# A change to a kernel

A Trainium2 kernel in raw Bass. Each change is traced through the code before it is run; then its result is given, and at the end why.

## The inputs

From the reference program:

~~~python
D_MODEL = 1024
BATCH = 1
SEQ = 1024
DEPTH = 2
GRID_W = 64
CTX_LEN = 256
NORM_EPS = 1e-6
ROPE_BASE = 10000.0
Q_BLOCK = 128
MLA_HEADS = 6
MLA_Q_RANK = 256
MLA_KV_RANK = 128
MLA_NOPE = 64
MLA_ROPE = 32
MLA_V = 64
MLA_WIDTH = MLA_HEADS * MLA_V
MLA_SCALE = (MLA_NOPE + MLA_ROPE) ** -0.5
SWA_HEADS = 6
SWA_KV_HEADS = 2
SWA_REP = SWA_HEADS // SWA_KV_HEADS
SWA_HEAD_DIM = 64
SWA_WINDOW = 128
SWA_WIDTH = SWA_HEADS * SWA_HEAD_DIM
SWA_SCALE = SWA_HEAD_DIM ** -0.5
CONV_CH = 256
CONV_K = 3
MIX_WIDTH = MLA_WIDTH + SWA_WIDTH + CONV_CH
IN_SPLITS = (MLA_Q_RANK, MLA_KV_RANK, MLA_ROPE, SWA_WIDTH, SWA_KV_HEADS * SWA_HEAD_DIM, SWA_KV_HEADS * SWA_HEAD_DIM, CONV_CH, CONV_CH, CONV_CH)
IN_WIDTH = sum(IN_SPLITS)
N_EXPERTS = 16
EXPERT_FF = 512
EC_CAPACITY_FACTOR = 2
N_MOD = 6
DEPTH_2 = 1
CHUNK = 64
PLE_DIM = 256
ROPE_THETA = 10000.0
GLA_HEADS = 4
GLA_WIDTH = D_MODEL // 2
GLA_DK = GLA_WIDTH // 2 // GLA_HEADS
GLA_DV = GLA_WIDTH // GLA_HEADS
GLA_GATE_RANK = 16
def setup_inputs(seed=0):
    out = dict(first_inputs(seed))
    for name, value in second_inputs(seed + 1).items():
        if name != "x":
            out[name + "_2"] = value
    return out
def setup_inputs(seed=0):
    import zlib
    import numpy as np
    out = dict(_drawn_inputs(seed))
    spreads = {}
    factors = {'norm1_g': 4.116,
     'mla_q_norm_g': 8.0,
     'mla_kv_norm_g': 8.0,
     'swa_sink': 8.0,
     'norm2_g': 4.761,
     'b_a_2': 2.957,
     'lam_q2_2': 8.0,
     'lam_k2_2': 8.0,
     'norm_ple_2': 3.056}
    for name, (base, spread) in spreads.items():
        noise = np.random.default_rng([zlib.crc32(name.encode()), seed]).standard_normal(out[name].shape)
        drawn = base * np.exp(spread * noise) if base else spread * noise
        out[name] = __import__('jax').numpy.asarray(drawn.astype(out[name].dtype))
    for name, factor in factors.items():
        out[name] = (out[name] * factor).astype(out[name].dtype)
    return out
~~~

## The kernel

This version passes the check below. Parts that the changes do not touch are left out, as marked.

~~~python
from contextlib import ExitStack, contextmanager
import math
import numpy as np
import concourse.bass as bass
from concourse import mybir
F32 = mybir.dt.float32
F32R = mybir.dt.float32r
BF16 = mybir.dt.bfloat16
U32 = mybir.dt.uint32
I32 = mybir.dt.int32
ALU = mybir.AluOpType
ACT = mybir.ActivationFunctionType
AX = mybir.AxisListType
P = 128
D = 1024
KD = D // P
NCTX, NLAT = 256, 1024
NT = NCTX + NLAT
TT = NT // P
CT = NCTX // P
EPS = 1e-6
LAYERS = 2
NE, FF = 16, 512
CAP_L, CAP_C = 2 * NLAT // NE, 2 * NCTX // NE
SLOTS = CAP_L + CAP_C
MLA_H, MLA_SCALE = 6, 96 ** -0.5
SWA_H, SWA_SCALE = 6, 64 ** -0.5
GRID_W = 64
ALL = [(0, NCTX), (NCTX, 512), (NCTX + 512, 512)]
LAT = ALL[1:]
XT0 = 0
HT0 = XT0 + KD * NT
PR0 = HT0 + KD * NT
FREE0 = PR0 + 15 * NT
ARENA = 50000
SEL0 = ARENA - 160
def sl(i, n=1):
    return bass.ds(i, n)
def flat(ap):
    return ap.rearrange("p a n -> p (a n)")
class Links:
    def __init__(self, eng, sem):
        self.eng, self.sem, self.n, self.base = eng, sem, 0, 0
    def __call__(self, ins):
        self.n += 1
        ins.then_inc(self.sem, 1)
        self.eng.wait_ge(self.sem, self.base + self.n)
class Kernel:
    def __init__(self, nc, ctx, aps, columns):
        self.nc, self.a, self.v = nc, aps, columns
        dram = lambda name, *shape: nc.dram_tensor(name, shape, F32, kind="Internal").ap()
        self.parked = dram("parked", P, KD, NT)
        self.rows = dram("rows", NT, D)
        self.moe = [dram(f"moe{l}", NT, D) for l in range(LAYERS)]
        self.arena_at, self.tensors = (nc.sbuf_base + 31) // 32 * 32, {}
        ctx.enter_context(nc.sbuf_tensor("arena", [P, ARENA], F32))
        self.psum = ctx.enter_context(nc.psum_tensor("psum", [P, 8 * 512], F32))
        self.bank = [self.psum[:, 512 * b:512 * (b + 1)] for b in range(8)]
        self.pools = [[ctx.enter_context(nc.semaphore(f"stage{k}_{i}")) for i in range(44)] for k in range(2)]
        self.swdge = [[ctx.enter_context(nc.semaphore(f"rows{l}_{i}")) for i in range(7)] for l in range(LAYERS)]
        self.turn = 0
# ... lines 62 to 68 stand in the diff
        self.cond = const("cond", [P, 2 * KD])
        self.cond_e = const("cond_e", [P, 2 * KD])
        self.mods = const("mods", [P, LAYERS * 6 * KD, 2])
        self.dec, self.blast = const("dec", [P, 2 * 16]), const("blast", [P, 2 * 16])
        self.lam, self.dgain = const("lam", [P, 4]), const("dgain", [P, 4])
        self.negsink = const("negsink", [P, 6 * LAYERS])
        self.gain = const("gain", [P, LAYERS * 2 * KD, 2])
    def at(self, off, *shape, dt=F32):
        n = math.prod(shape)
        assert off + n <= ARENA, (off, shape)
        for r0, r1 in ((XT0, HT0), (HT0, PR0), (PR0, ARENA)):
            if dt == F32 and r0 <= off and off + n <= r1:
                start, size = r0, r1 - r0
                break
        else:
            head = off % 8
            start, size = off - head, head + n
        key = (start, size, dt)
        if dt != F32 or key not in self.tensors:
            name = f"words{start}_{len(self.tensors)}"
            self.tensors[key if dt == F32 else name] = t = self.nc.alloc_sbuf_tensor_at(
                name, [P, size], dt, offset=self.arena_at + 4 * start)
        else:
            t = self.tensors[key]
        v = t[:, off - start:off - start + n]
        if len(shape) == 2:
            v = v.rearrange("p (a b) -> p a b", a=shape[0])
        if len(shape) == 3:
            v = v.rearrange("p (a b c) -> p a b c", a=shape[0], b=shape[1])
        return v
    def part(self, off, *shape):
        return self.at(off, *shape, dt=F32R)
    @contextmanager
    def stage(self):
        nc = self.nc
        mine, before = self.pools[self.turn % 2], self.pools[(self.turn + 1) % 2]
        left = list(mine)
        with nc.Block(no_gpsimd_drain=True) as block:
            if self.turn:
                @block.gpsimd
                def _(pool):
                    pool.sem_clear(range(before[0].num, before[-1].num + 1))
            yield block, (lambda n=1: left.pop(0) if n == 1 else [left.pop(0) for _ in range(n)])
        self.turn += 1
def loop(eng, n, body):
    body(0, True)
    if n > 1:
        with eng.Fori(1, n) as i:
            body(i, False)
def linear(k, M, KT, chunks, w_tile, rhs, evac, engines, wide=P, wring=FREE0, before=None, more=None):
    C = len(chunks)
    ring = k.at(wring, 2, KT * wide)
    with k.stage() as (block, sem):
        loaded, full, free = sem(2), sem(2 * C), sem(2 * C)
        own = {"act": sem(), "dve": sem()}
        pre = sem()
        if more:
            more(block, sem)
        @block.sync
        def _(sp):
            if before:
                before(sp, pre)
            def body(i, first, js=(0, 1)):
                for j in js:
                    if not first:
                        sp.wait_ge(full[j * C + C - 1], i)
                    sp.dma_start(ring[:, j, :], w_tile(2 * i + j)).then_inc(loaded[j], 16)
            halves(sp, M, body)
        @block.tensor
        def _(pe):
            def body(i, first, js=(0, 1)):
                for j in js:
                    pe.wait_ge(loaded[j], 16 * i + 16)
                    for c, (t0, n) in enumerate(chunks):
                        b = j * C + c
                        if not first:
                            pe.wait_ge(free[b], i)
                        for kt in range(KT):
                            mm = pe.matmul(k.bank[b][0:wide, 0:n], ring[:, j, kt * wide:(kt + 1) * wide],
                                           rhs(kt, t0, n), start=(kt == 0), stop=(kt == KT - 1))
                        mm.then_inc(full[b], 1)
            halves(pe, M, body)
        def drain(eng, name):
            link = Links(eng, own[name])
# ... lines 153 to 189 left out
class Modulation:
    GROUPS, SLOTS, G = 12, 4, 4
    def __init__(self, k, l, sem, at, banks, columns):
# ... lines 193 to 195 left out
        self.banks, self.columns = banks, columns
        self.loaded, self.made, self.taken, self.turned, self.own = sem(self.SLOTS), sem(), sem(), sem(), sem()
    def groups(self, eng, body, start=0):
        loop(eng, self.GROUPS // self.SLOTS, lambda i, first: [body(i, j, first) for j in range(self.SLOTS)])
    def load(self, sp, which="all"):
# ... lines 201 to 205 left out
        if which in ("first", "all"):
            for j in range(self.SLOTS):
                body(0, j, True)
        if which in ("rest", "all"):
            with sp.Fori(1, self.GROUPS // self.SLOTS) as i:
                for j in range(self.SLOTS):
                    body(i, j, False)
    def multiply(self, pe):
        k = self.k
        def turn(i, j):
            g = self.SLOTS * i + j
            pe.wait_ge(self.taken, g + 1)
            for q in range(self.G):
                mm = pe.matmul(k.bank[self.columns][:, sl(g * 2 * self.G + 2 * q, 2)],
                               self.rows[0:2, j % 2, q * P:(q + 1) * P], k.ident[0:2, 0:2], start=True, stop=True)
            mm.then_inc(self.turned, 1)
        def body(i, j, first):
            pe.wait_ge(self.loaded[j], 16 * i + 16)
            for kt in range(KD):
                mm = pe.matmul(k.bank[self.banks[j % 2]][0:2, :], k.cond[:, 2 * kt:2 * kt + 2],
                               self.ring[:, j, kt * 512:(kt + 1) * 512], start=(kt == 0), stop=(kt == KD - 1))
            mm.then_inc(self.made, 1)
            if j:
                turn(i, j - 1)
            elif not first:
                turn(i - 1, self.SLOTS - 1)
        self.groups(pe, body)
        turn(self.GROUPS // self.SLOTS - 1, self.SLOTS - 1)
    def take(self, act):
        def body(i, j, first):
            g = self.SLOTS * i + j
            act.wait_ge(self.made, g + 1)
            if not first or j >= 2:
                act.wait_ge(self.turned, g - 1)
            act.activation(self.rows[0:2, j % 2, :], self.k.bank[self.banks[j % 2]][0:2, :], ACT.Copy).then_inc(self.taken, 1)
        self.groups(act, body)
    def finish(self, dve):
        k, l = self.k, self.l
        link = Links(dve, self.own)
        n = 6 * KD
        dve.wait_ge(self.turned, self.GROUPS)
        per_part = lambda c, n: k.vec[:, c:c + n].rearrange("p (m a) -> p m a", a=1).to_broadcast([P, n, 2])
        link(dve.tensor_tensor(k.mods[:, l * n:(l + 1) * n, :],
                               k.bank[self.columns][:, 0:2 * n].rearrange("p (m s) -> p m s", s=2),
                               per_part(k.v["ada_b"] + l * n, n), ALU.add))
        for which, name in ((0, "norm1_g"), (1, "norm2_g")):
            sc0 = l * n + (1 + 3 * which) * KD
            A = k.gain[:, (l * 2 + which) * KD:(l * 2 + which + 1) * KD, :]
            link(dve.tensor_scalar(A, k.mods[:, sc0:sc0 + KD, :], 1.0, None, ALU.add))
            link(dve.tensor_tensor(A, A, per_part(k.v[name] + l * KD, KD), ALU.mult))
def setup(k):
    a = k.a
    x, e = k.cond, k.cond_e
    with k.stage() as (block, sem):
        ld, cl, ex, ld2, xin, cond_set = [sem() for _ in range(6)]
        m = Modulation(k, 0, sem, PR0, (0, 1), 2)
        @block.sync
        def _(sp):
            sp.dma_start(x[:, :], a["cond"]).then_inc(ld2, 16)
            sp.dma_start(k.ident[:, :], a["ident"]).then_inc(ld, 16)
            m.load(sp, "first")
            sp.dma_start(k.vec[:, :], a["vec"]).then_inc(ld, 16)
            sp.dma_start(k.bmask[:, :], a["band_mask"]).then_inc(ld, 16)
            m.load(sp, "rest")
            sp.dma_start(k.at(XT0, KD, NT), a["x"]).then_inc(xin, 16)
            sp.wait_ge(xin, 16)
        @block.tensor
        def _(pe):
            pe.wait_ge(cond_set, 1)
            pe.wait_ge(ld, 48)
            m.multiply(pe)
        @block.scalar
        def _(act):
            act.wait_ge(ld2, 16)
            act.activation(e[:, :], x[:, :], ACT.Exp, scale=-1.0).then_inc(ex, 1)
            m.take(act)
        @block.vector
        def _(dve):
            link = Links(dve, cl)
            dve.wait_ge(ex, 1)
            link(dve.tensor_scalar(e[:, :], e[:, :], 1.0, None, ALU.add))
# ... lines 287 to 292 stand in the diff
            dve.tensor_scalar(k.negsink[:, :], k.vec[:, k.v["sink"]:k.v["sink"] + 6 * LAYERS], -1.0, None, ALU.mult)
            m.finish(dve)
def to_features(k, src, tiles, t0, out, stage_at, engines=("act", "dve")):
    rows = k.at(stage_at, 2, D)
    srcv = src.rearrange("(t p) n -> t p n", p=P)
    with k.stage() as (block, sem):
        loaded, full, free = sem(2), sem(4), sem(4)
        @block.sync
        def _(sp):
            def body(i, first):
                for j in range(2):
                    if not first:
                        sp.wait_ge(full[2 * j + 1], i)
                    sp.dma_start(rows[:, j, :], tile_of(srcv, 2 * i + j)).then_inc(loaded[j], 16)
            loop(sp, tiles // 2, body)
        @block.tensor
        def _(pe):
            def body(i, first):
                for j in range(2):
                    pe.wait_ge(loaded[j], 16 * i + 16)
                    for q in range(2):
                        b = 2 * j + q
                        if not first:
                            pe.wait_ge(free[b], i)
                        for f in range(4):
                            c0 = (4 * q + f) * P
                            mm = pe.transpose(k.bank[b][:, f * P:(f + 1) * P], rows[:, j, c0:c0 + P], k.ident[:, :])
                        mm.then_inc(full[b], 1)
            loop(pe, tiles // 2, body)
        def drain(eng, qs):
            def body(i, first):
                for j in range(2):
                    for q in qs:
                        b = 2 * j + q
                        eng.wait_ge(full[b], i + 1)
                        out(eng, q, t0 + (2 * i + j) * P, k.bank[b], free[b])
            loop(eng, tiles // 2, body)
        if engines[0] == "act":
            @block.scalar
            def _(act):
                drain(act, (0,))
        @block.vector
        def _(dve):
            drain(dve, (1,) if engines[0] == "act" else (0, 1))
def copy(eng, out, in_):
    if "Scalar" in type(eng).__name__:
        return eng.activation(out, in_, ACT.Copy)
    return eng.tensor_copy(out, in_)
class Norm:
    def __init__(self, k, sem, src, dst, KT, chunks, gain, shift, at_, width=D, each=False, parts=None,
                 parked=None, banks=range(8)):
        self.k, self.src, self.dst, self.gain, self.shift, self.width = k, src, dst, gain, shift, width
        self.parts, self.parked, self.banks = parts, parked, banks
        self.sq, self.rs = k.at(at_, 4, 512), k.at(at_ + 2048, 3, 512)
        if each:
            self.work = [(t0, n, [kt]) for kt in range(KT) for t0, n in chunks]
# ... lines 349 to 355 stand in the diff
        def squares(c, part):
            if c >= len(work):
                return
            t0, n, kts = work[c]
            for s, kt in list(enumerate(kts, upto[c]))[part]:
                if s >= 4:
                    act.wait_ge(self.summed, s - 3)
                act.activation(sq[:, s % 4, 0:n], src[:, kt, t0:t0 + n], ACT.Square).then_inc(self.squared, 1)
        def finish(c):
            t0, n, kts = work[c]
            for s, kt in enumerate(kts, upto[c]):
                x = dst[:, kt, t0:t0 + n]
                if self.parts:
                    act.wait_ge(self.scaled, s + 1)
                    out = self.parts[0](kt, t0, n)
                    act.activation(out, x, ACT.Identity, bias=self.shift(kt, t0) if self.shift else 0.0).then_inc(self.hi_set, 1)
                elif self.shift:
                    act.wait_ge(self.scaled, s + 1)
                    act.activation(x, x, ACT.Identity, bias=self.shift(kt, t0))
# ... lines 375 to 382 stand in the diff
        for c, (t0, n, kts) in enumerate(self.work if self.parts else []):
            for s, kt in enumerate(kts, self.upto[c]):
                if kt % 2:
                    pool.wait_ge(self.hi_set, s + 1)
                    x = self.dst[:, kt, t0:t0 + n]
                    if self.shift:
                        pool.tensor_scalar(x, x, self.shift(kt, t0), None, ALU.add).then_inc(self.shifted, 1)
                        pool.wait_ge(self.shifted, s // 2 + 1)
                    pool.tensor_tensor(self.parts[1](kt, t0, n), x, self.parts[0](kt, t0, n).bitcast(F32),
                                       ALU.subtract).then_inc(self.odd_set, 1)
    def sums(self, pe, c):
        if c < len(self.work):
            k, (t0, n, kts) = self.k, self.work[c]
            for s, kt in enumerate(kts, self.upto[c]):
                pe.wait_ge(self.squared, s + 1)
                pe.matmul(k.bank[self.banks[c]][:, 0:n], k.ones[:, :], self.sq[:, s % 4, 0:n],
                          start=(kt == kts[0]), stop=(kt == kts[-1])).then_inc(self.summed, 1)
    def pe(self, pe):
# ... lines 401 to 414 stand in the diff
                dve.scalar_tensor_tensor(dst[:, kt, t0:t0 + n], src[:, kt, t0:t0 + n], self.gain(kt, t0),
                                         rs[:, c % 3, 0:n], ALU.mult, ALU.mult).then_inc(self.scaled, 1)
            for s, kt in enumerate(kts if self.parts else [], self.upto[c]):
                if kt % 2 == 0:
                    dve.wait_ge(self.hi_set, s + 1)
                    dve.scalar_tensor_tensor(self.parts[1](kt, t0, n), dst[:, kt, t0:t0 + n],
                                             self.shift(kt, t0) if self.shift else 0.0,
                                             self.parts[0](kt, t0, n).bitcast(F32), ALU.add, ALU.subtract).then_inc(self.even_set, 1)
    def begin(self, pe):
        self.sums(pe, 0)
    def ready(self, pe, kt, c):
        if kt == 0:
            self.sums(pe, c + 1)
        pe.wait_ge(self.odd_set if kt % 2 else self.even_set, (self.upto[c] + kt) // 2 + 1)
class Parts:
    def __init__(self, k, sem, src, KT, chunks, parts):
        self.src, self.KT, self.chunks, self.parts = src, KT, chunks, parts
        self.hi_set, self.even_set, self.odd_set = sem(), sem(), sem()
    def rest(self, eng, c, kt):
        t0, n = self.chunks[c]
        eng.wait_ge(self.hi_set, self.KT * c + kt + 1)
        eng.tensor_tensor(self.parts[1](kt, t0, n), self.src[:, kt, t0:t0 + n], self.parts[0](kt, t0, n).bitcast(F32),
                          ALU.subtract).then_inc(self.odd_set if kt % 2 else self.even_set, 1)
    def ready(self, pe, kt, c):
        pe.wait_ge(self.odd_set if kt % 2 else self.even_set, (self.KT * c + kt) // 2 + 1)
    def act(self, act):
        for c, (t0, n) in enumerate(self.chunks):
            for kt in range(self.KT):
                act.activation(self.parts[0](kt, t0, n), self.src[:, kt, t0:t0 + n], ACT.Copy).then_inc(self.hi_set, 1)
    def pool(self, pool):
        for c, (t0, n) in enumerate(self.chunks):
            for kt in range(self.KT):
                if kt % 2:
                    self.rest(pool, c, kt)
    def dve(self, dve):
        for c, (t0, n) in enumerate(self.chunks):
            for kt in range(0, self.KT, 2):
                self.rest(dve, c, kt)
    def begin(self, pe):
        pass
def norm(k, src, dst, KT, chunks, gain, shift, at_=FREE0, width=D, each=False):
    with k.stage() as (block, sem):
        m = Norm(k, sem, src, dst, KT, chunks, gain, shift, at_, width=width, each=each)
        block.scalar(m.act)
        block.tensor(m.pe)
        block.vector(m.dve)
def split_linear(k, M, KT, chunks, w_tile, x, evac, engines, wring, make=None, before=None, more=None, whi=None, wide=P):
    C, W = len(chunks), KT * wide
    raw, lo = k.at(wring, 2, W), k.part(wring, 2, W)
    hi = k.part(wring + 2 * W if whi is None else whi, 2, W)
    N = M // 2
    def walk(eng, body):
        odd = M % 2
        body(0, True, M == 2, (0, 1))
        if N > 2 - odd:
            with eng.Fori(1, N - (1 - odd)) as i:
                body(i, False, False, (0, 1))
        if odd:
            body(N, False, True, (0,))
        elif N > 1:
            body(N - 1, False, True, (0, 1))
    with k.stage() as (block, sem):
        loaded, full, free = sem(2), sem(2 * C), sem(2 * C)
        w_hi, w_lo, pre = sem(), sem(), sem()
        own = {"act": sem(), "dve": sem()}
        m = make(sem) if make else None
        if more:
            more(block, sem)
        if m:
            block.gpsimd(m.pool)
        @block.sync
        def _(sp):
            def body(i, first, last, js):
                for j in js:
                    if not first:
                        sp.wait_ge(full[j * C + C - 1], i)
                    sp.dma_start(raw[:, j, :], w_tile(2 * i + j)).then_inc(loaded[j], 16)
                if first and before:
                    before(sp, pre)
            walk(sp, body)
# ... lines 495 to 515 left out
        def drain(eng, name, split):
            link = Links(eng, own[name])
# ... lines 518 to 552 left out
def prepare(k, l, with_ctx):
# ... lines 554 to 563 left out
    with k.stage() as (block, sem):
        ld, swapped, used, tfull, tfree, own, own2, z, y = [sem() for _ in range(9)]
        @block.sync
        def _(sp):
            for dst, src in ((cos, "swa_cos"), (sin, "swa_sin"), (mcos, "mla_cos"), (msin, "mla_sin"), (swap, "swap32")):
                sp.dma_start(dst, k.a[src]).then_inc(ld, 16)
# ... lines 570 to 598 left out
        def _(dve):
            link = Links(dve, own)
            dve.wait_ge(ld, 80)
            for s, m in enumerate(turned):
                for c in range(2):
# ... lines 604 to 609 left out
                    link(dve.tensor_tensor(x, x, tmp[:, c, :], ALU.add))
# ... lines 611 to 613 left out
            link(dve.tensor_tensor(kr, kr, tmpm[64:96, :], ALU.add))
            for f in range(2):
                dve.wait_ge(z, 2)
                for n, (t0, ln) in enumerate(seq):
                    zz, yy = PR[:, CC + f, :], PR[:, CU + f, :]
                    link(dve.tensor_scalar(yy[:, t0:t0 + ln], zz[:, t0:t0 + ln], taps(1, f), None, ALU.mult))
                    link(dve.scalar_tensor_tensor(yy[:, t0 + 1:t0 + ln], zz[:, t0:t0 + ln - 1], taps(0, f),
                                                  yy[:, t0 + 1:t0 + ln], ALU.mult, ALU.add))
                    ins = dve.scalar_tensor_tensor(yy[:, t0:t0 + ln - 1], zz[:, t0 + 1:t0 + ln], taps(2, f),
                                                   yy[:, t0:t0 + ln - 1], ALU.mult, ALU.add)
                    if n == len(seq) - 1:
                        ins.then_inc(y, 1)
def attention(k, n_it, scale, nk, qcols, kcols, load_q, chunks, v, out, sink=None, at_=TAB0):
# ... lines 627 to 643 left out
    for n, _ in chunks:
# ... lines 645 to 649 left out
    with k.stage() as (block, sem):
        q_in, s_full, nb_set, p_set, pt_full, pt_act, pt_dve, pv_done, raw_set, o_out, own = [sem() for _ in range(11)]
# ... lines 652 to 727 left out
        def _(act):
            def exps(s, i):
# ... lines 730 to 734 left out
                ins = act.activation(pr[:, s % 2, 0:wide], k.psum[:, base:base + wide], ACT.Exp, bias=nb[:, j, h:h + 1], scale=scale)
                if sink is not None:
                    ins = act.activation(pr[:, s % 2, wide:wide + 1], sink[:, h:h + 1], ACT.Exp, bias=nb[:, j, h:h + 1], scale=-1.0)
# ... lines 738 to 763 left out
        def _(dve):
            link = Links(dve, own)
            def part_max(s, i, part):
# ... lines 767 to 775 left out
                if sink is None:
                    ins = dve.tensor_scalar(nb[:, j, h:h + 1], mx[:, j, h:h + 1], -scale, None, ALU.mult)
                else:
                    ins = dve.tensor_scalar(nb[:, j, h:h + 1], mx[:, j, h:h + 1], -scale, sink[:, h:h + 1], ALU.mult, ALU.min)
                ins.then_inc(nb_set, 1)
            def outputs(s, i):
# ... lines 782 to 784 left out
                link(dve.reciprocal(rec[0:64, s % 2, :], raw[64:P, s % 2, :]))
# ... lines 786 to 876 left out
def latent_projections(k, l, with_ctx):
# ... lines 878 to 885 left out
    def evac_q(eng, m, t0, n, bank, link, free, pre):
# ... lines 887 to 897 left out
        eng.tensor_tensor(rot, rot, tmp[64:96, c, :], ALU.add).then_inc(free, 1)
# ... lines 899 to 960 left out
def residual(k, M, KT, chunks, w_tile, rhs, gate, before=None, wring=FREE0, make=None):
    XT = k.at(XT0, KD, NT)
    def evac(eng, m, t0, n, bank, link, free, pre):
# ... lines 964 to 967 left out
        if g is None:
            eng.tensor_tensor(x, bank[:, 0:n], x, ALU.add).then_inc(free, 1)
        else:
            eng.scalar_tensor_tensor(x, bank[:, 0:n], g, x, ALU.mult, ALU.add).then_inc(free, 1)
# ... lines 972 to 978 left out
def norm_and_park(k, parts, XT, chunks, gain, shift, at_, banks):
    made = {}
    def make(sem):
        made["parked"] = sem()
        made["norm"] = Norm(k, sem, XT, XT, KD, chunks, gain, shift, at_, parts=parts, parked=made["parked"], banks=banks)
# ... lines 984 to 989 left out
def first_half(k, l):
# ... lines 991 to 1018 left out
    norm(k, lat, lat, 1, ALL, lambda kt, t0: vcol("kv_norm", l), None, width=128, at_=TAB0)
    cq = PR[:, CQ:CQ + 2, :]
    norm(k, cq, cq, 2, rest, lambda kt, t0: vcol("q_norm", 2 * l + kt), None, width=256, at_=TAB0)
# ... lines 1022 to 1029 left out
def route(k, l, with_ctx):
# ... lines 1031 to 1043 left out
    with k.stage() as (block, sem):
        ld, full, free, sent = sem(), sem(4), sem(4), sem(2)
        m1 = Modulation(k, l + 1, sem, PR0 + 5000, (2, 3), 1) if l + 1 < LAYERS else None
        lg, sub, ex, aff, afft, top, picked, back, own = [sem() for _ in range(9)]
# ... lines 1048 to 1099 left out
        def _(act):
            out_rows(act, 0)
            act.wait_ge(sub, 1)
            act.activation(sm[:, tiles[0]:, :], sm[:, tiles[0]:, :], ACT.Exp).then_inc(ex, 1)
# ... lines 1104 to 1106 left out
        def _(dve):
            link = Links(dve, own)
# ... lines 1109 to 1118 left out
            link(dve.reciprocal(st[:, 1, 0:n], st[:, 1, 0:n]))
# ... lines 1120 to 1135 left out
            for s, (a0, nt, c0, cap) in enumerate(sets):
                r, a = ((rl, al), (rc, ac))[s]
                b = k.bank[0][0:cap, 2 * s * NE:2 * (s + 1) * NE]
                dve.tensor_scalar(r[0:cap, :], b[:, 0:NE], float(a0), None, ALU.add)
# ... lines 1140 to 1142 left out
def experts(k, l, with_ctx):
# ... lines 1144 to 1167 left out
    with k.stage() as (block, sem):
# ... lines 1169 to 1187 left out
        def _(pool):
# ... lines 1189 to 1210 left out
            def body(i, first, last):
                for j in range(2):
# ... lines 1213 to 1219 left out
                    pool.indirect_dma_start(acc, bass.IndirectOffsetOnAxis(ap=lslot[j], axis=0), ys[:, j, :], None,
                                            compute_op=ALU.add).then_inc(s_done, 16)
                    if with_ctx:
# ... lines 1223 to 1226 left out
                        pool.indirect_dma_start(acc, bass.IndirectOffsetOnAxis(ap=cslot[j], axis=0), yc[0:CAP_C, j, :], None,
                                                compute_op=ALU.add).then_inc(sc_done, 16)
# ... lines 1229 to 1296 left out
        def _(act):
            take_x(act, 0, 0, GA, x_act)
            def body(i, first, last):
                for j in range(2):
# ... lines 1301 to 1312 left out
                    for h in range(2):
                        act.wait_ge(y_full, YF * e + h + (2 if with_ctx else 1))
                        act.activation(ys[:, j, 512 * h:512 * h + 512], k.bank[5 + h][:, :], ACT.Copy,
                                       scale=aslot[:, j:j + 1]).then_inc(y_act, 1)
# ... lines 1317 to 1337 left out
def combine(k, l, with_ctx):
    XT = k.at(XT0, KD, NT)
    def part(tiles, t0):
        def add(eng, q, tok, bank, free):
            for f in range(4):
                x = flat(XT[:, 4 * q + f:4 * q + f + 1, sl(tok, P)])
                ins = eng.scalar_tensor_tensor(x, bank[:, f * P:(f + 1) * P], mod(k, l, 5, 4 * q + f, t0), x, ALU.mult, ALU.add)
            ins.then_inc(free, 1)
        to_features(k, k.moe[l][t0:t0 + tiles * P, :], tiles, t0, add, PR0, engines=("dve", "dve"))
# ... lines 1347 to 1359 left out
DH, DSCALE = 4, 64 ** -0.5
# ... lines 1361 to 1376 left out
def decays(k):
# ... lines 1378 to 1380 left out
    with k.stage() as (block, sem):
        ld, zf, zs, ab, ex, ln, own, ebs, kds, kde = [sem() for _ in range(10)]
# ... lines 1383 to 1395 left out
        def _(act):
            for f in range(2):
                for c in range(2):
                    act.wait_ge(zf, 2 * f + c + 1)
                    act.activation(b[:, f, 512 * c:512 * c + 512], k.bank[2 * f + c][:, :], ACT.Identity,
                                   bias=k.vec[:, k.v["b_a"] + f:k.v["b_a"] + f + 1]).then_inc(zs, 1)
            act.wait_ge(ab, 1)
            act.activation(eb, eb, ACT.Exp, scale=-1.0).then_inc(ex, 1)
            act.wait_ge(ab, 2)
            act.activation(eb, eb, ACT.Ln).then_inc(ln, 1)
            act.wait_ge(ebs, 1)
            act.activation(eb, b, ACT.Exp).then_inc(ex, 1)
            act.activation(enb, b, ACT.Exp, scale=-1.0).then_inc(ex, 1)
            act.wait_ge(kds, 1)
            act.activation(b, b, ACT.Exp).then_inc(kde, 1)
        @block.vector
        def _(dve):
            link = Links(dve, own)
# ... lines 1414 to 1417 left out
            dve.tensor_scalar(eb, eb, 1.0, None, ALU.add).then_inc(ab, 1)
# ... lines 1419 to 1422 left out
            for f in range(2):
                ins = dve.tensor_tensor_scan(b[:, f, :], keep, enb[:, f, :], 0.0, ALU.mult, ALU.add)
# ... lines 1425 to 1440 left out
def linear_attention(k):
# ... lines 1442 to 1444 left out
    S = k.at(PR0 + GV * NLAT, 2, NCH, P)
# ... lines 1446 to 1449 left out
    with k.stage() as (block, sem):
        ld, vt, vt_a, vt_d, s_ready, af, aset, ofull, oout, dsf, own, zer = [sem() for _ in range(12)]
# ... lines 1452 to 1519 left out
        def _(dve):
            link = Links(dve, own)
# ... lines 1522 to 1527 left out
            for n in range(NCH - 1):
# ... lines 1529 to 1531 left out
                for f in range(2):
                    ins = dve.scalar_tensor_tensor(S[:, f, n + 1, :], S[:, f, n, :], k.dec[:, f * NCH + n:f * NCH + n + 1],
                                                   k.bank[6 + n % 2][:, f * P:(f + 1) * P], ALU.mult, ALU.add)
# ... lines 1535 to 1550 left out
def rotary2(k):
# ... lines 1552 to 1561 left out
    with k.stage() as (block, sem):
        ld, own, red, trig, swapped, used, le, ls = [sem() for _ in range(8)]
# ... lines 1564 to 1579 left out
        def _(act):
            act.wait_ge(ls, 1)
            act.activation(lam[:, 0:2], lam[:, 0:2], ACT.Exp).then_inc(le, 1)
            act.wait_ge(red, 1)
            act.activation(sn, sn, ACT.Sin, scale=inv[:, 1:2]).then_inc(trig, 1)
            act.activation(cs, cs, ACT.Sin).then_inc(trig, 1)
        @block.vector
        def _(dve):
            link = Links(dve, own)
# ... lines 1589 to 1598 left out
            link(dve.tensor_scalar(lam[:, 2:3], lam[:, 2:3], LAM_INIT, None, ALU.add))
# ... lines 1600 to 1604 left out
            link(dve.tensor_scalar(t1, t1, MAGIC, None, ALU.add))
            link(dve.tensor_scalar(t1, t1, MAGIC, None, ALU.subtract))
            for c in (c1, c2, c3):
                link(dve.scalar_tensor_tensor(sn, t1, -c, sn, ALU.mult, ALU.add))
            link(dve.tensor_scalar(sn, sn, 3.141592, -3.141592, ALU.min, ALU.max))
            link(dve.scalar_tensor_tensor(cs, sn, -1.0, sn, ALU.mult, ALU.max))
            dve.tensor_scalar(cs, cs, -1.0, math.pi / 2, ALU.mult, ALU.add).then_inc(red, 1)
            dve.wait_ge(trig, 2)
            for s in range(2 * DH):
                for c in range(2):
# ... lines 1615 to 1620 left out
                    link(dve.tensor_tensor(x, x, tmp[:, c, :], ALU.add))
def differential_attention(k):
# ... lines 1623 to 1630 left out
    with k.stage() as (block, sem):
        ld, vt, vt_a, s_full, nbs, ps, own, w1, w2, tfull, t_a, t_d, of, oo, fs, rec = [sem() for _ in range(16)]
# ... lines 1633 to 1687 left out
        def _(act):
# ... lines 1689 to 1691 left out
            def exps(n):
                keys = (units[n][1] + 1) * P
                for m in range(2):
# ... lines 1695 to 1697 left out
                    act.activation(pr[:, n % 2, m, 0:keys], k.psum[:, 1024 * m:1024 * m + keys], ACT.Exp,
                                   bias=st[:, n % 2, m, 1:2], scale=DSCALE, accum_out=st[:, n % 2, m, 2:3]).then_inc(ps, 1)
# ... lines 1700 to 1717 left out
        def _(dve):
            link = Links(dve, own)
# ... lines 1720 to 1727 left out
            for n, (h, i) in enumerate(units):
                dve.wait_ge(ps, 2 * n + 2)
                s0, s1 = st[:, n % 2, 0, :], st[:, n % 2, 1, :]
                link(dve.reciprocal(s1[:, 3:4], s1[:, 2:3]))
                dve.tensor_scalar(s1[:, 3:4], s1[:, 3:4], k.lam[:, 2:3], None, ALU.mult).then_inc(fs, 1)
                link(dve.reciprocal(s0[:, 3:4], s0[:, 2:3]))
# ... lines 1734 to 1758 left out
def feed_up(k, gain):
# ... lines 1760 to 1766 left out
    bias = lambda m: k.vec[:, sl(k.v["conv_b_2"] + m)]
# ... lines 1768 to 1772 left out
    with k.stage() as (block, sem):
        loaded, full, free, conv, gel, own = sem(2), sem(4), sem(4), sem(), sem(), sem()
        w_hi, w_lo, parked = sem(), sem(), sem()
        m_ = Norm(k, sem, XT, XT, KD, LAT, gain, None, PR0, parts=x, parked=parked, banks=(6, 7))
# ... lines 1777 to 1828 left out
        def _(dve):
            link = Links(dve, own)
# ... lines 1831 to 1837 left out
            def body(i, first, last):
                n0 = link.n
                link.base = 0 if first else i * body.steps + lead - n0
                for j in range(2):
# ... lines 1842 to 1847 left out
                    link(dve.tensor_scalar(y, U[:, j, 2:NLAT + 2], tap(2, m), bias(m), ALU.mult, ALU.add))
                    link(dve.scalar_tensor_tensor(y, U[:, j, 1:NLAT + 1], tap(1, m), y, ALU.mult, ALU.add))
                    dve.scalar_tensor_tensor(y, U[:, j, 0:NLAT], tap(0, m), y, ALU.mult, ALU.add).then_inc(conv, 1)
# ... lines 1851 to 1858 left out
def second_block(k):
# ... lines 1860 to 1867 left out
    norm(k, g, g, GH, LAT, vcol("gla_norm"), None, at_=XT0, width=P, each=True)
    d = MIX[:, GH:GH + DH, :]
    norm(k, d, d, DH, LAT, lambda kt, t0: k.dgain[:, kt:kt + 1], None, at_=XT0, width=P, each=True)
# ... lines 1871 to 1886 left out
    split_linear(k, KD, KD, LAT, lambda m: tile_of(k.a["w_ple_gate_2"], m), parts, evac_gate, ["act", "act"], FREE0 + 2048,
                 make=lambda sem: Norm(k, sem, XT, lo_place, KD, LAT, vcol("norm_ple"), None, PR0, parts=parts, banks=(6, 7)))
# ... lines 1889 to 1891 left out
    def evac_p(eng, m, t0, n, bank, link, free, pre):
# ... lines 1893 to 1895 left out
        eng.tensor_tensor(x, x, g, ALU.add).then_inc(free, 1)
# ... lines 1897 to 2031 left out
~~~

## The check

Each version is built for the chip and then run in the instruction-level simulator with its race detector on. The run must end, and the outputs must be finite and agree with the reference within bounds. A version can fail by a data race, a semaphore race, a deadlock, NaN or inf, wrong values, a read of memory that it has not written, or a refusal by the build. The simulator fills memory that was never written with NaN and refuses most reads of bytes that still belong to an earlier tile.

## Change 1, to the kernel above

~~~diff
--- before.py
+++ after.py
@@ -62,7 +62,7 @@
         def const(name, shape, dt=F32):
             return ctx.enter_context(nc.sbuf_tensor(name, shape, dt))
         self.ident = const("ident", [P, P])
-        self.ones = const("ones", [P, P])
+        self.ones, self.eps = const("ones", [P, P]), const("eps", [P, 1])
         self.sink_values = const("sink_values", [P, P])
         self.vec = const("vec", [P, aps["vec"].shape[1]])
         self.bmask = const("bmask", [P, 3 * P], BF16)
@@ -287,6 +287,7 @@
             link(dve.reciprocal(e[:, :], e[:, :]))
             dve.tensor_tensor(x[:, :], x[:, :], e[:, :], ALU.mult).then_inc(cond_set, 1)
             dve.memset(k.ones[:, :], 1.0)
+            dve.memset(k.eps[:, :], EPS)
             dve.memset(k.sink_values[:, 0:64], 0.0)
             dve.memset(k.sink_values[:, 64:P], 1.0)
             dve.wait_ge(ld, 48)
@@ -349,7 +350,7 @@
         else:
             self.work = [(t0, n, list(range(KT))) for t0, n in chunks]
         self.upto = [sum(len(kts) for _, _, kts in self.work[:c]) for c in range(len(self.work) + 1)]
-        self.squared, self.summed, self.own, self.biased, self.rooted, self.scaled = [sem() for _ in range(6)]
+        self.squared, self.summed, self.logged, self.rooted, self.scaled = [sem() for _ in range(5)]
         self.hi_set, self.even_set, self.odd_set, self.shifted = [sem() for _ in range(4)]
     def act(self, act):
         sq, rs, src, dst, work, upto = self.sq, self.rs, self.src, self.dst, self.work, self.upto
@@ -375,8 +376,12 @@
         squares(0, slice(0, None))
         for c, (t0, n, kts) in enumerate(work):
             squares(c + 1, slice(0, 2))
-            act.wait_ge(self.biased, c + 1)
-            act.activation(rs[:, c % 3, 0:n], rs[:, c % 3, 0:n], ACT.Sqrt).then_inc(self.rooted, 1)
+            act.wait_ge(self.summed, upto[c + 1])
+            r = rs[:, c % 3, 0:n]
+            act.activation(r, self.k.bank[self.banks[c]][:, 0:n], ACT.Ln, bias=self.k.eps[:, :], scale=1.0 / self.width)\
+               .then_inc(self.logged, 1)
+            act.wait_ge(self.logged, c + 1)
+            act.activation(r, r, ACT.Exp, scale=-0.5).then_inc(self.rooted, 1)
             squares(c + 1, slice(2, None))
             finish(c)
     def pool(self, pool):
@@ -401,14 +406,9 @@
         for c in range(len(self.work)):
             self.sums(pe, c)
     def dve(self, dve):
-        k, rs, src, dst = self.k, self.rs, self.src, self.dst
-        link = Links(dve, self.own)
+        rs, src, dst = self.rs, self.src, self.dst
         for c, (t0, n, kts) in enumerate(self.work):
-            dve.wait_ge(self.summed, self.upto[c + 1])
-            dve.tensor_scalar(rs[:, c % 3, 0:n], k.bank[self.banks[c]][:, 0:n], 1.0 / self.width, EPS, ALU.mult, ALU.add)\
-               .then_inc(self.biased, 1)
             dve.wait_ge(self.rooted, c + 1)
-            link(dve.reciprocal(rs[:, c % 3, 0:n], rs[:, c % 3, 0:n]))
             if c == 0 and self.parked is not None:
                 dve.wait_ge(self.parked, 16)
             for kt in kts:
~~~

### Trace

1. The hunks in order:
   - Constants: adds `self.eps`, a `[P, 1]` F32 SBUF tensor, after `ones`.
   - `setup`: adds `dve.memset(k.eps[:, :], EPS)` after the `ones` memset.
   - `Norm.__init__`: `own` and `biased` go and `logged` comes, so the list drops from six semaphores to five.
   - `Norm.act`: a wait on `summed`, an `Ln` from PSUM `banks[c]` into `rs[:, c % 3]`, a wait on `logged`, then an `Exp` in place that increments `rooted`.
   - `Norm.dve`: removes the `summed` wait, the `tensor_scalar` that wrote `rs[:, c % 3]`, and the `reciprocal` with its link. The `rooted` wait and the scaling remain.

2. Is `eps` written before its first read? The memset stands on the vector queue in `setup`, in its own `k.stage()` block, beside `dve.memset(k.ones[:, :], 1.0)`. Later stages read `ones` on PE and `eps` on ACT. `cond_set` does not cover the memset, but `m.finish(dve)` follows on the same queue, and the stage must end before a later block begins. The name is set in `__init__` and is the same in the reader. This closes for the same stage boundary that carries `vec` and `ones` to other engines.

3. Space and operands. `eps` takes 4 bytes per partition before padding; the total cannot be formed because the width of `vec` is not printed. The `Ln` reads PSUM on ScalarE and writes fp32 SBUF, with a `[P, 1]` bias and an immediate scale. The Trainium skill's ScalarE page gives out = func(scale * in + bias) with exactly such operands, so the form is legal.

4. Values. `Ln(sum / width + 1e-6)` followed by `Exp(-0.5 * y)` is (sum / width + eps)^-0.5, which equals the old `Sqrt` and `reciprocal`. The argument is at least 1e-6, so `Ln` stays finite. `width` is passed as before (1024, 128, 256 or P). No change of result arises from the algebra.

5. `Ln` to `Exp` on one engine. `Ln` increments `logged`, and `act.wait_ge(self.logged, c + 1)` precedes `Exp`. For c = 0 the wait is 1, for c = 7 it is 8, with one increment per c. Only this `Ln` increments `logged`, so the read after write is ordered.

6. Does the moved `summed` wait deadlock? For KT = 8, c = 0, ACT issues squares 0 to 7, where s = 7 waits for `summed` 4. It then issues squares 8 and 9 of chunk 1, which wait for 5 and 6. All are met by PE's eight sums of chunk 0. Then `summed >= 8` is met too. With one kt per item, `squares(c + 1)` at s = c + 1 waits for at most c - 2, and the next wait is for c + 1. Both come from sums whose squares are already issued. In `split_linear`, `begin` issues chunk 0's sums, and `ready` with kt 0 issues chunk c + 1's before waiting on a part. No cycle appears.

7. The removed DVE `summed` wait also protected the in-place write to `dst` from the ACT squares still reading `src`. Now DVE waits for `rooted >= c + 1`. That increment comes from `Exp`, after ACT waited for `summed >= upto[c + 1]`, which PE raises only after `squared` of the same kts. The order reaches DVE transitively, so this one closes.

8. PSUM banks. The reader moves from DVE to ACT. In the plain `norm`, `banks=range(8)`, and eight work items take eight different banks, so no sums overwrite a bank being read. With `banks=(6, 7)` and two chunks each bank serves one chunk. Any later PE use after `ready` follows `even_set` or `odd_set`, which follow `scaled`, `rooted` and the `Ln`. The parts of `split_linear` that assign those banks are left out.

9. The `rs` ring has three slots: `k.at(at_ + 2048, 3, 512)`. Who may reuse slot 0 at c = 3? Formerly the first writer at c was DVE's `tensor_scalar`, behind the wait of the linked `reciprocal` of c - 2, which DVE issued after its own scaling reads of c - 3, and ACT's `Sqrt` waited for `biased`. Now the first writer is ACT's `Ln`. It needs an order after the DVE read `rs[:, c % 3, 0:n]` of item c - 3.

10. Which call has more than three work items? `norm(k, d, d, DH, LAT, ..., None, at_=XT0, width=P, each=True)` has `DH = 4` and two LAT chunks, so `self.work` holds 8 items of one kt each. Slot 0 serves c = 0, 3, 6; slot 1 serves 1, 4, 7; slot 2 serves 2, 5. The three-chunk ALL calls and two-chunk LAT calls without `each` never reuse a slot.

11. Is there a wait on `scaled` in ACT for that call? `finish(c)` waits for `scaled` only under `if self.parts:` or `elif self.shift:`. Here `parts` is None and `shift` is None, so `finish` issues nothing. Running ACT by hand:
   - c = 0: squares 0 and 1, wait `summed` 1, `Ln` and `Exp` into slot 0, `rooted` 1.
   - c = 1: square 2, wait `summed` 2, slot 1.
   - c = 2: square 3, wait `summed` 3, slot 2.
   - c = 3: square 4 after `summed` 1, wait `summed` 4, `Ln` writes slot 0.
   - c = 7: wait `summed` 8, `Ln` writes slot 1, last read by DVE at c = 4.

12. Could `summed` carry DVE's progress? PE's `sums` waits only for `squared`, raised by ACT. `logged` is raised by ACT as well. No wait on this path takes an increment from DVE. The removed `biased` was the sole edge from DVE back to ACT for these calls. DVE's `scalar_tensor_tensor` of c = 0 reads slot 0 and increments `scaled` to 1, which ACT never awaits here. Hence the read at c = 0 and the `Ln` write at c = 3 have no order. The skill's architecture page says engines run in parallel and synchronize only through semaphores.

13. Does `g`, the neighbouring call, matter? `norm(k, g, g, GH, LAT, ..., None, ..., each=True)` has the same shape of fault and comes earlier; GH's definition is left out, but any value of 2 or more gives at least four items. Earlier calls in the first block (`lat` with 3 items, `cq` with at most 3) do not wrap.

14. Weighing: constants, values, semaphores and banks hold. The unordered reuse of `rs` slots 0, 1 and 2 between DVE reads and ACT writes is in the structure of every schedule, in the `each=True` norms of the second block. Timing may still give right numbers, since ACT runs several instructions per item, but a detector that looks for ordering should report it. The forecast is a data race on `rs`.

Verdict before the run: it fails with a data race (chance of passing: 6 in 100).

### Result

The version failed with a data race.

~~~text
RaceCondition: Single-core race (core 0)
WRITE(words0_1_106) without proper synchronization with prior op READ(words0_1_106) which is DVE instruction #3106, but this WRITE is only synchronized with DVE instructions through #3105.
Prior Instruction I-24561 : DVE TensorScalarPtr wait:S[stage0_3]>=1 out=[dt.float32@words10240_2_452_set+256:[[10240, 128], [1, 512]]] in=[dt.float32@words10240_2_452_set+256:[[10240, 128], [1, 512]], dt.float32@vec_set+176:[[640, 128], [1, 1]], dt.float32@words0_1_106_set+2048:[[10240, 128], [1, 512]]] op0=AluOpType.mult reverse0=False op1=AluOpType.mult reverse1=False apply_transpose=False is_tensor_scalar_addr=False is_scalar_tensor_tensor=True is_tensor_tensor_scan=False negate_second_output=False  update:S[stage0_4]++1
Current Instruction I-24515 : ACT Activation wait:S[stage0_1]>=4 out=[dt.float32@words0_1_106_set+2048:[[10240, 128], [1, 512]]] in=[dt.float32@psum_set+1536:[[4096, 128], [1, 512]], dt.float32@eps_set:[[1, 128], [1, 1]], 0.0078125, 0] func=ActivationFunctionType.Ln  update:S[stage0_2]++1
~~~

## Trying a fix

Steps 9 to 13 found it. The prior line, `wait:S[stage0_3]>=1`, reads `rs` slot 0 at words0+2048 for c = 0; its `vec` gain marks the `gla_norm` call. The current `Ln`, reading psum+1536 (bank 3), writes that slot for c = 3.

~~~diff
--- before.py
+++ after.py
@@ -378,4 +378,6 @@
             squares(c + 1, slice(0, 2))
             act.wait_ge(self.summed, upto[c + 1])
+            if c >= 3:
+                act.wait_ge(self.scaled, upto[c - 2])
             r = rs[:, c % 3, 0:n]
             act.activation(r, self.k.bank[self.banks[c]][:, 0:n], ACT.Ln, bias=self.k.eps[:, :], scale=1.0 / self.width)\
~~~

DVE raises `scaled` once per kt, so the count `upto[c - 2]` covers every read of item c - 3: 1 at c = 3, 5 at c = 7. Those scalings need only `rooted` up to c - 2, which ACT raised earlier, so no cycle forms. Later increments of `scaled` come from the same DVE queue, after the counted ones. Calls with three items or fewer are unchanged. The remaining risk is a second fault hidden behind the first, in values or in the left-out parts. Chance of passing: 91 in 100.

The patched version passed the check.

The run confirms that the race on `rs` is gone and that the wait neither deadlocks nor bares another fault; the patched version was not run on a chip. The patch cures the fault: the wait covers each reuse of a slot, at c = 3 to 7 in the `d` call. It gives up only ACT's freedom to run further ahead of DVE than the three slots allow, and keeps the whole change. Where `finish` already waits for `scaled`, the new wait is redundant.

## Why change 1 failed

The rule comes from the message and the Trainium skill's architecture page: engines run in parallel, and unsynchronized access to the same memory is a real hazard. Before the change, DVE's own `tensor_scalar` was the first writer of a reused slot, ordered after its earlier reads by the wait of the linked `reciprocal` of item c - 2, and `biased` then held ACT's `Sqrt`. A chip could scale with a later item's factor, or with the logarithm that `Ln` leaves there before `Exp`, if DVE fell three items behind; not run.

The trace in hindsight. The forecast was right. Steps 9, 11 and 12 decided it, and they hold: three slots, an item 3 `Ln` into slot 0, and no wait on DVE progress when `parts` and `shift` are None. Step 10 worked from the `d` call; step 13 correctly noted that the `g` call comes earlier, and that is the call the message shows. GH is not printed, and step 13 said so. The bound of 3 items for `cq` rests on an unprinted `rest`, and the bank use inside `split_linear` in step 8 rests on left-out lines. The patched version's pass settles the doubts about deadlock, the space for `eps` and legality for the build and the simulator only.

To carry over. When the first writer of a ring slot moves to another engine, look for a wait that orders the new writer after the old reader's completion, directly or through another engine, at the first trip that reuses a slot, in the call with the most items and the fewest optional waits.
